# A change to a kernel

A Trainium2 kernel in raw Bass. Each change is traced through the code before it is run; then its result is given, and at the end why.

## The inputs

From the reference program:

~~~python
D_MODEL = 1024
BATCH = 1
SEQ = 512
DEPTH = 2
A_HEADS = 8
HEAD_DIM = 64
A_WIDTH = A_HEADS * HEAD_DIM
IDX_HEADS = 4
IDX_DIM = 64
TOPK_MAX = 256
Q_BLOCK = 128
ATTN_SCALE = HEAD_DIM ** -0.5
IDX_SCALE = (IDX_DIM ** -0.5) * (IDX_HEADS ** -0.5)
ROPE_THETA = 500000.0
ROT_DIM = HEAD_DIM // 4
B_HEADS = 4
B_DK = 32
B_DV = 64
B_KWIDTH = B_HEADS * B_DK
B_VWIDTH = B_HEADS * B_DV
GATE_RANK = 16
GATE_TAU = 16.0
CHUNK = 64
POOL_WINDOWS = (2, 4, 8, 16)
C_GROUPS = 4
C_GROUP_DIM = 64
C_WIDTH = C_GROUPS * C_GROUP_DIM
MIX_WIDTH = A_WIDTH + B_VWIDTH + C_WIDTH
SPLIT_SIZES = (
    A_WIDTH, A_WIDTH, A_WIDTH,
    IDX_HEADS * IDX_DIM, IDX_DIM, IDX_HEADS,
    B_KWIDTH, B_KWIDTH, B_VWIDTH, B_VWIDTH,
    GATE_RANK,
    C_WIDTH,
)
IN_WIDTH = sum(SPLIT_SIZES)
D_FF = 2816
CONV_WIDTH = 3
EPS = 1e-6
DEPTH_2 = 4
GRID_W = 64
CTX_LEN = 256
N_MIXERS = 3
MIX_WIDTH_2 = D_MODEL
A_HEADS_2 = 16
A_KV_HEADS = 4
A_GROUP = A_HEADS_2 // A_KV_HEADS
WIN_H = 8
WIN_W = 16
def setup_inputs(seed=0):
    out = dict(first_inputs(seed))
    for name, value in second_inputs(seed + 1).items():
        if name != "x":
            out[name + "_2"] = value
    return out
def setup_inputs(seed=0):
    import zlib
    import numpy as np
    out = dict(_drawn_inputs(seed))
    spreads = {}
    factors = {'b_gate': 8.0,
     'gla_norm_g': 5.83,
     'conv_b': 6.623,
     'final_norm_g': 2.865,
     'norm_g_2': 8.0,
     'ada_b_2': 7.922,
     'a_q_g_2': 8.0,
     'a_k_g_2': 8.0,
     'b_q_g_2': 8.0,
     'b_k_g_2': 8.0,
     'b_rpb_2': 8.0,
     'c_q_g_2': 8.0,
     'c_k_g_2': 8.0,
     'c_lam_q1_2': 64.0,
     'c_lam_k1_2': 64.0,
     'c_lam_q2_2': 7.657,
     'c_lam_k2_2': 8.0,
     'c_subln_g_2': 8.0}
    for name, (base, spread) in spreads.items():
        noise = np.random.default_rng([zlib.crc32(name.encode()), seed]).standard_normal(out[name].shape)
        drawn = base * np.exp(spread * noise) if base else spread * noise
        out[name] = __import__('jax').numpy.asarray(drawn.astype(out[name].dtype))
    for name, factor in factors.items():
        out[name] = (out[name] * factor).astype(out[name].dtype)
    return out
~~~

## The kernel

This version passes the check below. Parts that the changes do not touch are left out, as marked.

~~~python
from contextlib import ExitStack, contextmanager
import numpy as np
import concourse.bass as bass
from concourse import mybir
ALU = mybir.AluOpType
ACT = mybir.ActivationFunctionType
AX_X = mybir.AxisListType.X
F32 = mybir.dt.float32
F32R = mybir.dt.float32r
I32 = mybir.dt.int32
ds = bass.ds
P = 128
D = 1024
KD = D // P
S = 512
CTX = 256
N = S + CTX
# ... lines 18 to 36 left out
SWAPS = 4
# ... lines 38 to 43 left out
Q_WGU = Q_CB + FC
Q_POOL = Q_WGU + P
Q_ALL = Q_POOL + 2 * P
NEAR = 2 * P
# ... lines 48 to 54 stand in the diff
CONTEXT_GOES_ON = [i < LAYERS - 1 for i in range(LAYERS)]
LAMBDA_INIT = [0.8 - 0.6 * float(np.exp(-0.3 * i)) for i in range(LAYERS)]
NT = N // P
PAIRS2 = 8
K_TILES = [2, 8, 8]
GRID, ROWS = 64, S // 64
R_ADA, R_G, R_QG, R_KG, R_SUB, R_ALL = np.cumsum([0, 24, 8, 1, 1, 1]).tolist()
# ... lines 62 to 64 left out
    sems = [nc.alloc_semaphore(name=f"{name}_{at}") for name in names]
# ... lines 66 to 69 left out
def sbuf(nc, mem, name, shape, dtype=F32):
    return mem.enter_context(nc.sbuf_tensor(f"{name}_{nc.next_id()}", shape, dtype))
# ... lines 72 to 89 left out
LOADED = [f"loaded{i}" for i in range(RING)]
# ... lines 91 to 98 left out
def split_low(nc, pool, M, WS, pos, count, high, split, after=lambda j: None):
    after(0)
    for j in range(1, count):
        pool.wait_ge(high, j)
        nc.gpsimd.tensor_tensor(WS[j % 2][:, 1, :], M.W[:, (pos + j) % RING, :], WS[j % 2][:, 0, :],
                                ALU.subtract).then_inc(split, 1)
# ... lines 105 to 107 left out
def head_low(nc, M, slot):
    return nc.gpsimd.tensor_tensor(M.head[:, 1, :], M.W[:, slot % RING, :], M.head[:, 0, :], ALU.subtract)
def split_product(pe, out, a, b, start, stop):
    for n, (i, j) in enumerate(((0, 0), (0, 1), (1, 0))):
        last = pe.matmul(out, a(i), b(j), start=start and n == 0, stop=stop and n == 2)
    return last
def keep_running(pe, M, n, bank):
    for _ in range(n):
        pe.matmul(M.ps[:, bank, 256:512], M.const[:, C_ID:C_ID + P], M.const[:, 0:2 * P], start=True, stop=True)
def segments(n):
    return [(c, min(c + 512, n)) for c in range(0, n, 512)]
class SquareSum:
    SEMS = "squared", "squares_added", "summed", "rooted", "inverted"
    def __init__(self, nc, M, n, sq, added, sems):
        self.nc, self.M, self.n, self.sq, self.added = nc, M, n, sq, added
# ... lines 123 to 136 left out
    def sum_and_spread(self, pe):
        summed, rooted, inverted = self.ends
# ... lines 139 to 143 left out
        pe.wait_ge(inverted, 1)
        spread_root(pe, self.M, self.n)
    def root(self, act):
        summed, rooted, inverted = self.ends
        act.wait_ge(summed, 1)
        column_root(self.nc, self.M, self.n).then_inc(rooted, 1)
    def invert(self, dve):
        summed, rooted, inverted = self.ends
        dve.wait_ge(rooted, 1)
        self.nc.vector.reciprocal(self.M.rstd[:, 0:self.n // P], self.M.rstd[:, 0:self.n // P]).then_inc(inverted, 1)
def column_sums(pe, M, squares, bank, start, stop):
    for m in range(squares.shape[1] // P):
        last = pe.matmul(M.ps[:, bank + m, 0:1], squares[:, m * P:(m + 1) * P], M.const[:, C_ONE:C_ONE + 1],
# ... lines 157 to 161 left out
def spread_root(pe, M, n):
    for m in range(n // P):
        last = pe.matmul(root_columns(M, n)[:, m * P:(m + 1) * P], M.rstd[:, m:m + 1].broadcast_to([P, P]),
                         M.const[:, C_ID:C_ID + P], start=True, stop=True)
    return last
def root_columns(M, n):
    return M.ps[:, 7, 0:n] if n <= 512 else M.ps[:, 6:8, :].rearrange("p b n -> p (b n)")[:, 0:n]
def by_columns(ap):
    return ap.rearrange("p (r c) -> p c r", c=GRID)
def between_blocks(nc, M, ctx, pars, params2, const2, const2_dram):
# ... lines 172 to 186 stand in the diff
                sp.wait_ge(pars_loaded, 32)
                sp.wait_ge(moved, 16 * KD)
            @block.scalar
            def _(act):
                for k in range(KD):
# ... lines 192 to 195 left out
                    for c in range(2 * (k - 3), 2 * (k - 2)) if 3 <= k < 7 else ():
                        nc.scalar.activation(ctx_squares[:, c, :], M.xT[:, c, S:N], ACT.Square
                                             ).then_inc(ctx_squared, 1)
                act.wait_ge(added, 1)
                column_root(nc, M, N).then_inc(rooted, 1)
            @block.gpsimd
            def _(pool):
                def pair(x, k, done, summed):
                    pool.wait_ge(done, k + 2)
                    nc.gpsimd.tensor_tensor(x[:, k, :], x[:, k, :], x[:, k + 1, :], ALU.add).then_inc(summed, 1)
                for k in range(0, KD, 2):
                    pair(squares, k, squared, paired)
# ... lines 208 to 213 stand in the diff
                    pe.wait_ge(paired, i + 1)
                    last = column_sums(pe, M, squares[:, 2 * i, :], 0, i == 0, i == KD // 2 - 1)
                    for c in range(2 * (i - 2), 2 * (i - 1)) if i >= 2 else ():
                        pe.wait_ge(ctx_paired, c + 1)
                        last = column_sums(pe, M, ctx_squares[:, 2 * c, :], QT, c == 0, c == KD // 2 - 1)
                last.then_inc(added, 1)
                pe.wait_ge(inverted, 1)
                spread_root(pe, M, N)
            @block.vector
            def _(dve):
# ... lines 224 to 228 left out
                dve.wait_ge(pars_loaded, 32)
                nc.vector.tensor_scalar(pars[:, :, R_QG], pars[:, :, R_QG], HEAD ** -0.5, None, ALU.mult)
                modulate(nc, M, pars, 0, Chain(dve, vector_step))
                dve.wait_ge(rooted, 1)
                nc.vector.reciprocal(M.rstd[:], M.rstd[:]).then_inc(inverted, 1)
class NormedInput:
    SEMS = "scaled", "shifted", "input_high", "low_even", "low_odd"
    def __init__(self, nc, M, n, gains, shifts, h, sems):
        self.nc, self.M, self.n, self.gains, self.shifts, self.h = nc, M, n, gains, shifts, h
# ... lines 238 to 254 left out
    def make_low(self, engine, api, k):
        engine.wait_ge(self.high, k + 1)
        api.tensor_tensor(self.M.hs[:, 1, k, :self.n], self.h[:, k % 4, :self.n], self.M.hs[:, 0, k, :self.n],
                          ALU.subtract).then_inc(self.low[k % 2], 1)
# ... lines 259 to 267 left out
def start(nc, M, stream, x, const, const1, final_g, cond, positions, params):
# ... lines 269 to 273 left out
    with ExitStack() as mem:
# ... lines 275 to 277 left out
        with stage(nc, "head_split", "pos_loaded", "const_loaded", "cond_loaded", "ones_loaded", "rest_loaded", "vector_step",
                   "reduced", "squared", "eps_set", "paired", "summed", "rooted", "inverted",
                   *[f"x{i}_loaded" for i in range(4)]) as (block, sems):
            head_split, *sems = sems
            pos_loaded, const_loaded, cond_loaded, ones_loaded, rest_loaded, vector_step, reduced, squared = sems[:8]
            eps_set, paired, summed, rooted, inverted = sems[8:13]
            x_loaded = sems[13:]
            @block.sync
            def _(sp):
                for i in range(4):
                    sp.dma_start(M.xT[:, 2 * i:2 * i + 2, 0:S], x[:, 2 * i:2 * i + 2, :]).then_inc(x_loaded[i], 16)
                    if i == 0:
                        sp.dma_start(pos[:], positions.broadcast_to([P, S])).then_inc(pos_loaded, 16)
                        sp.dma_start(M.const1[:], const1).then_inc(const_loaded, 16)
                        sp.dma_start(M.const[:], const).then_inc(ones_loaded, 16)
# ... lines 293 to 299 left out
            def _(pe):
                pe.wait_ge(ones_loaded, 16)
# ... lines 302 to 304 left out
                for i, k in enumerate(range(KD // 2, KD, 2)):
# ... lines 306 to 308 left out
                pe.wait_ge(inverted, 1)
# ... lines 310 to 321 left out
            def _(dve):
                step = Chain(dve, vector_step)
# ... lines 324 to 328 left out
                step(nc.vector.tensor_scalar(turns[:], turns[:], magic, None, ALU.subtract))
# ... lines 330 to 337 left out
                dve.wait_ge(rooted, 1)
                nc.vector.reciprocal(M.rstd[:, 0:QT], M.rstd[:, 0:QT]).then_inc(inverted, 1)
            @block.scalar
            def _(act):
# ... lines 342 to 352 left out
                column_root(nc, M, S).then_inc(rooted, 1)
# ... lines 354 to 357 left out
def in_projection(nc, M, stream, first, pos, h):
# ... lines 359 to 362 left out
    with ExitStack() as mem:
# ... lines 364 to 372 left out
        with stage(nc, *LOADED, "high", "split", "multiplied", "evicted", "gates_copied", "act_copied", "cos_part",
                   "sin_part", "lead_cos", "turned", "logits_done", "relu_done", "relu_used", "wi_scaled", "scored",
                   "causal", "first_mask", "vector_step", *[f"swapped{i}" for i in range(SWAPS)],
                   "gate_done", "gate_biased", "log_step", "log_done", "decay_step", "eb_done", "kd_done", "kd_turned",
                   *NormedInput.SEMS
# ... lines 378 to 380 left out
            logits_done, relu_done, relu_used, wi_scaled, scored, causal, first_mask, vector_step = sems[10:18]
# ... lines 382 to 428 left out
            def _(pe):
# ... lines 430 to 436 left out
                def logits(m):
                    for u, (um, hd) in enumerate(units):
# ... lines 439 to 459 left out
                for n, t in enumerate(LATER_TILES):
# ... lines 461 to 476 left out
                for m in range(QT):
                    last = pe.transpose(M.ps[:, 3, m * P:(m + 1) * P], kd[:, m * P:(m + 1) * P],
                                        M.const[:, C_ID:C_ID + P])
# ... lines 480 to 537 left out
            def _(dve):
                def turn(n):
                    part, x = swap[:, n % SWAPS, :], M.prj[:, turned_tiles[n], :]
                    swap_landed(dve, n)
                    nc.vector.tensor_tensor(part, part, M.sin[:], ALU.mult).then_inc(sin_part, 1)
# ... lines 543 to 548 left out
                    nc.vector.tensor_tensor(x, x, part, ALU.add).then_inc(turned, 1)
# ... lines 550 to 556 left out
                for u, (m, hd) in enumerate(units):
                    dve.wait_ge(relu_done, u + 1)
                    n = (m + 1) * P
                    if hd == 0:
                        ins = nc.vector.tensor_scalar(score[:, m, 0:n], relu[:, u % 2, 0:n], wi[:, m, 0:1],
                                                      None, ALU.mult)
                    else:
                        ins = nc.vector.scalar_tensor_tensor(score[:, m, 0:n], relu[:, u % 2, 0:n],
                                                             wi[:, m, hd:hd + 1], score[:, m, 0:n],
                                                             ALU.mult, ALU.add)
                    ins.then_inc(relu_used, 1)
# ... lines 568 to 575 left out
                def steps(instruction_of):
                    nonlocal done
                    for m in tiles:
                        if done >= QT - 1:
                            dve.wait_ge(vector_step, done - QT + 2)
                        instruction_of(m).then_inc(vector_step, 1)
# ... lines 582 to 617 left out
                nc.vector.tensor_tensor(subs(soft[:]), last, subs(decay[:]), ALU.subtract).then_inc(decay_step, 1)
# ... lines 619 to 624 left out
def linear_stage(nc, M, stream, first, pos, n, consume, scratch=None, source=None, KC=KD,
                 out=None, next_par=None):
    slots = KD * KC // KD
    with nc.sbuf_tensor(f"WS_{nc.next_id()}", [P, 2, SLOT], F32R) as odd, stage(
            nc, *LOADED, "high", "split", "multiplied", "tile_taken", "source_high", "source_split",
            "stored", "par_loaded", *SquareSum.SEMS) as (block, sems):
# ... lines 631 to 694 left out
        def _(dve):
            if source is not None:
                for k in range(KC):
                    dve.wait_ge(source_high, k + 1)
                    nc.vector.tensor_tensor(M.hs[:, 1, k, 0:n], source[:, k, 0:n], M.hs[:, 0, k, 0:n],
                                            ALU.subtract).then_inc(source_split, 1)
# ... lines 701 to 709 left out
class Modulation:
    SEMS = (*LOADED, "row_done", "row_copied", "columns_done")
    def __init__(self, nc, M, row, index, stream, first, pos, sems, banks, columns):
        self.nc, self.M, self.index, self.stream, self.first, self.pos = nc, M, index, stream, first, pos
        self.loaded, (self.row_done, self.row_copied, self.columns_done) = sems[:RING], sems[RING:]
        self.banks, self.columns = banks, columns
        self.row = row
# ... lines 717 to 769 left out
class FarFactors:
    SEMS = "far_cleared", "far_diff", "far_exped", "far_done"
    def __init__(self, nc, M, mem):
        self.nc, self.M = nc, M
# ... lines 774 to 778 left out
    def differences(self, pool):
# ... lines 780 to 786 left out
        for a in range(1, BLOCKS):
            g.tensor_tensor(self.keys[:, a - 1, :, 0:a * R], ends[:, :, a - 1:a].broadcast_to([P, NSUB, a * R]),
                            decay[:, :, 0:a * R], ALU.subtract).then_inc(self.far_diff, 1)
# ... lines 790 to 806 left out
class MixedIn:
    SEMS = (*Modulation.SEMS, "pool_step", "pooled", "mixed", "mix_taken", *FarFactors.SEMS)
# ... lines 809 to 811 left out
        self.nc, self.M, self.far = nc, M, far
        self.modulation_at = index, stream, first, pos
        sb = lambda name, shape: sbuf(nc, mem, name, shape)
        self.row = sb("row", [P, 3 * D])
        self.u, self.v, self.w = sb("u", [P, 2, 16 + S]), sb("v", [P, 2, 16 + S]), sb("w", [P, 2, S])
    def use(self, sems):
        n = len(Modulation.SEMS)
        self.modulation = Modulation(self.nc, self.M, self.row, *self.modulation_at, sems[:n], (5,),
# ... lines 820 to 862 left out
    def __init__(self, nc, M, mem, n_queries, n_keys, q_tile, q_scale, k_tile, band=None):
        self.nc, self.n_keys, self.scale, self.band = nc, n_keys, q_scale, band
# ... lines 865 to 909 left out
class FirstRows:
    SEMS = "queries_high", "queries_low", "keys_high", "keys_low", "band_loaded", "windowed", "fronts_copied"
    def __init__(self, operands, q_cols, k_cols):
        self.o, self.band, self.q_cols, self.k_cols = operands, operands.band, q_cols, k_cols
# ... lines 914 to 941 left out
        for hd in range(2):
# ... lines 943 to 984 left out
def difference_attention(nc, M, W, operands, v_col, out, gate, minus):
# ... lines 986 to 991 left out
    with ExitStack() as mem:
# ... lines 993 to 1001 left out
        with stage(nc, "scored", "maxed", "exped", "inverted", "weight_known", "combined", "turned",
# ... lines 1003 to 1069 left out
            def _(act):
                for x in range(X + 6):
                    if 4 <= x < X + 4:
                        p, m = works[x - 4][1:3]
                        act.wait_ge(weighted, x - 3)
                        act.wait_ge(inverted, x - 3)
# ... lines 1076 to 1112 left out
            def _(dve):
                for x in range(X + 8):
                    if 1 <= x <= X:
                        y = x - 1
                        dve.wait_ge(exped, 2 * y + 2)
                        nc.vector.reciprocal(inv[:, 2 * y:2 * y + 2], total[:, 2 * y:2 * y + 2]).then_inc(inverted, 1)
                        dve.wait_ge(inverted, y + 1)
# ... lines 1120 to 1149 left out
        pairs = max(p for p, *_ in groups) + 1
        order = {(p, m): x for x, (_, p, m, *_) in enumerate(works)}
        per_pair = len(order) // pairs
        widths = per_pair * P
        with stage(nc, "vector_step", "mean_done", "rooted", "factor_done", "act_scaled", "dve_scaled", "out_turned",
                   "gated") as (block, sems):
            vector_step, mean_done, rooted, factor_done, act_scaled, dve_scaled, out_turned, gated = sems
# ... lines 1157 to 1159 left out
            def _(act):
                act.wait_ge(mean_done, 1)
                nc.scalar.activation(c1[:], c1[:], ACT.Sqrt).then_inc(rooted, 1)
                act.wait_ge(factor_done, 1)
                for p in range(pairs):
                    for t in range(half):
                        o = M.prj[:, p, t * P:(t + 1) * P]
                        ins = nc.scalar.activation(o, o, ACT.Copy, scale=column(p, t))
                    ins.then_inc(act_scaled, 1)
# ... lines 1169 to 1180 left out
            def _(dve):
# ... lines 1182 to 1190 left out
                dve.wait_ge(rooted, 1)
# ... lines 1192 to 1194 left out
                for q in range(pairs + 2):
                    if q < pairs:
                        for t in range(half, per_pair):
                            o = M.prj[:, q, t * P:(t + 1) * P]
                            ins = nc.vector.tensor_scalar(o, o, column(q, t), None, ALU.mult)
                        ins.then_inc(dve_scaled, 1)
# ... lines 1201 to 1205 left out
                    nc.vector.scalar_tensor_tensor(
                        out[:, p, 0:widths], M.ps[:, b:b + 2, :].rearrange("p b n -> p (b n)")[:, 0:widths], gate[1],
                        M.prj[:, gate[0] + p, 0:widths], ALU.mult, ALU.mult).then_inc(gated, 1)
# ... lines 1209 to 1212 left out
def attention_by_keys(nc, M, W, operands, v_col, out, gate=None, bias=None, side=None):
# ... lines 1214 to 1223 left out
    with ExitStack() as mem:
# ... lines 1225 to 1228 left out
        with stage(nc, "scored", "biased", "maxed", "exped", "inverted", "turned", "turn_copied",
                   "dve_turn_copied", "weighted", "gate_applied", "gated", "queries_high", "queries_low", "keys_high",
                   "keys_low", "band0_loaded", "band1_loaded", "windowed", "fronts_copied", *(side.SEMS if side else ())) as (block, sems):
# ... lines 1232 to 1270 left out
            def _(pe):
                for x in range(X + 2):
# ... lines 1273 to 1300 left out
                    if x >= 2:
# ... lines 1302 to 1314 left out
                        pe.wait_ge(inverted, y + 1)
# ... lines 1316 to 1362 left out
            def _(dve):
                def invert(y):
                    dve.wait_ge(exped, 2 * y + 2)
                    nc.vector.reciprocal(inv[:, 2 * y:2 * y + 2], total[:, 2 * y:2 * y + 2]).then_inc(inverted, 1)
                for x in range(X + 3):
                    if 1 <= x < X and not W.double(x):
                        invert(x - 1)
                    if x >= 3:
                        p, m = works[x - 3][1:3]
                        dve.wait_ge(weighted, x - 2)
                        for c, t, n in pieces(m):
                            dst, summed = out[:, p, t:t + n], M.ps[:, 7, c:c + n]
                            if gate is None:
                                ins = nc.vector.tensor_copy(dst, summed)
                            else:
                                ins = nc.vector.tensor_tensor(dst, summed, M.prj[:, gate[0] + p, t:t + n], ALU.mult)
                        ins.then_inc(gate_applied, 1)
                        dve.wait_ge(gate_applied, x - 2)
                        for c, t, n in pieces(m):
                            ins = nc.vector.tensor_tensor(out[:, p, t:t + n], out[:, p, t:t + n],
                                                          M.ps[:, 7, P + c:P + c + n], ALU.mult)
                        ins.then_inc(gated, 1)
# ... lines 1385 to 1420 left out
def gated_linear_attention(nc, M, far, index, stream, first, pos):
# ... lines 1422 to 1427 left out
    with ExitStack() as mem:
        sb = lambda name, shape: sbuf(nc, mem, name, shape)
        pair = sb("pair", [P, BLOCKS, R, NSUB, R])
        sums, after, fade = sb("sums", [P, S]), sb("after", [P, B_DV, NSUB]), sb("fade", [P, B_DV, NSUB])
        gained = sb("gained", [P, B_DV, NSUB])
        att = sb("att", [P, QT, B_H, P])
        row = sb("row", [P, 3 * D])
        sq, heads, rstd = sb("sq_o", [P, 2, S]), sb("heads", [P, 2, S]), sb("rstd_o", [P, 2, QT, 2])
        with stage(nc, "added", "gained_copied", "faded", "scanned", "cleared", "diff", "clamped", "exped", "times_k", "times_q",
                   "summed", "sums_copied", "att_summed", "att_copied", "out_done", "act_copied", "dve_copied", "squared",
                   "square_sum", "rooted", "inverted", "spread", "gated", "head_split",
                   *Modulation.SEMS) as (block_program, sems):
# ... lines 1440 to 1442 left out
            modulation = Modulation(nc, M, row, index, stream, first, pos, sems[24:], (6, 7), M.ps[:, 5, 0:6 * KD])
# ... lines 1444 to 1447 left out
            def _(pe):
# ... lines 1449 to 1527 left out
                pe.wait_ge(inverted, 1)
# ... lines 1529 to 1545 left out
            def _(act):
                rows = lambda g: modulation.copy_rows(act, range(g, g + 1))
# ... lines 1548 to 1580 left out
                nc.scalar.activation(rstd[:].rearrange("p i m x -> p (i m x)"), M.ps[:, 4, 0:4 * QT], ACT.Sqrt,
                                     bias=M.eps[:, 0:1], scale=1.0 / B_DV).then_inc(rooted, 1)
# ... lines 1583 to 1586 left out
            def _(dve):
# ... lines 1588 to 1593 left out
                for a in range(BLOCKS):
                    for i0, i1, n in wedges:
                        v.tensor_tensor(pair[:, a, i0:i1, :, 0:n], j_side(decay[:], a, i0, i1, n),
                                        i_side(decay[:], a, i0, i1, n), ALU.subtract).then_inc(diff, 1)
# ... lines 1598 to 1613 left out
                causal = const1[:, F_CAUS:F_CAUS + P].unsqueeze(1).broadcast_to([P, B_H, P])
# ... lines 1615 to 1625 left out
                dve.wait_ge(rooted, 1)
                v.reciprocal(rstd[:].rearrange("p i m x -> p (i m x)"), rstd[:].rearrange("p i m x -> p (i m x)")
                             ).then_inc(inverted, 1)
# ... lines 1629 to 1633 left out
def feed_forward(nc, M, stream, first, pos, gains, glu, consume, next_par):
    par = M.par
    with ExitStack() as mem:
# ... lines 1637 to 1641 left out
        with stage(nc, *LOADED, "high", "split", "multiplied", "a_copied", "tap", "silu_done", "b_taken",
                   "cleared", "glu_high", "glu_split", "tile_taken", "par_loaded", *NormedInput.SEMS,
                   *SquareSum.SEMS) as (block, sems):
# ... lines 1645 to 1648 left out
            squares = SquareSum(nc, M, S, cg[:, 0:2, :], cg[:, 2, :], sems[RING + 12 + len(NormedInput.SEMS):])
# ... lines 1650 to 1728 left out
            def _(dve):
# ... lines 1730 to 1735 left out
                for f in range(FC + 2):
                    if f >= 2:
                        dve.wait_ge(glu_high, f - 1)
                        nc.vector.tensor_tensor(glu[:, 1, f - 2, :], g[:, f % 2, :], glu[:, 0, f - 2, :],
                                                ALU.subtract).then_inc(glu_split, 1)
# ... lines 1741 to 1770 left out
def first_block(nc, M, stream, params):
    causal = lambda m: ((0, 0, (m + 1) * P),)
    with nc.Fori(0, DEPTH) as layer:
        base = layer * S_LAYER
        with ExitStack():
            half_stream = lambda name, chunks: nc.sbuf_tensor(f"{name}_{nc.next_id()}", [P, 2, chunks, S], F32R)
            with ExitStack() as mix:
# ... lines 1778 to 1790 left out
                with ExitStack() as sel:
# ... lines 1792 to 1795 left out
                    first_rows(nc, M, FirstRows(operands, (0, S), (0, S)))
# ... lines 1797 to 1810 left out
def modulate(nc, M, pars, i, step):
    par, mod = pars[:, i], M.mods[:, i]
    step(nc.vector.tensor_tensor(mod, mod, par[:, R_ADA:R_ADA + 3 * KD].unsqueeze(2).broadcast_to([P, 3 * KD, 2]),
# ... lines 1814 to 1818 left out
def values_projection(nc, M, stream, first, pos, gains, shifts, h):
# ... lines 1820 to 1823 left out
    with nc.sbuf_tensor(f"WS_{nc.next_id()}", [P, 2, SLOT], F32R) as odd, stage(
            nc, *LOADED, "high", "split", "multiplied", "copied",
            *NormedInput.SEMS) as (block, sems):
        WS = M.head, odd
        loaded, (high, split, multiplied, copied) = sems[:RING], sems[RING:RING + 4]
        normed = NormedInput(nc, M, N, gains, shifts, h, sems[RING + 4:])
# ... lines 1830 to 1868 left out
def tiles_projection(nc, M, stream, first, pos, widths, q_tiles, z_tile, rope, const2, modulate_next, rows_ahead=None,
                     map_weight=None):
    tiles = len(widths)
    gain = lambda t: M.par2[:, R_QG:R_QG + 1] if t < q_tiles else M.par2[:, R_KG:R_KG + 1]
    squares = M.prj[:, z_tile + 2:z_tile + 8, :]
# ... lines 1874 to 1880 stand in the diff
    pair_after = {z_tile + 2 + (i + 1) // 2: (2 * ((i + 1) // 2) - 1, 2 * ((i + 1) // 2)) for i in range(len(pairs) + 1)}
# ... lines 1882 to 1894 stand in the diff
        if map_weight:
            map_weight.use(sems[24:27])
        bank = lambda t: 2 * (t % 2)
        flat = lambda b, n: M.ps[:, b:b + 2, :].rearrange("p b n -> p (b n)")[:, 0:n]
        @block.sync
        def _(sp):
# ... lines 1901 to 1908 left out
            def wait_used(j):
                if rope and 0 <= j - 3 < z_tile:
# ... lines 1911 to 1916 left out
        def _(pool):
            def turn_cos(j):
                t = j - (2 if shared else 3)
                if rope and 0 <= t < z_tile:
# ... lines 1921 to 1926 stand in the diff
        @block.tensor
        def _(pe):
            def sum_rows(b):
                pe.wait_ge(squared, batches[b][-1] + 1)
                for i, (x, y) in enumerate(segments(N)):
                    for t in batches[b]:
                        if widths[t] > x:
                            u = t // 4
                            last = pe.matmul(M.ps[quarter(t), 4 + i, 0:y - x],
                                             const2[:, X_ROW + 30 - 2 * u:X_ROW + 62 - 2 * u],
                                             squares[:, t % 6, x:y], start=opens(t, x), stop=closes(t, x))
# ... lines 1938 to 1953 stand in the diff
                if t >= 2 + z_tile:
                    pe.wait_ge(gate_copied, t - 1 - z_tile)
                elif t >= 2:
                    pe.wait_ge(squared, t - 1)
                middle, end = pair_after.get(t, (-1, -1))
                for k in range(KD):
                    for i, (a, b) in enumerate(segments(widths[t])):
# ... lines 1961 to 1964 left out
                    if k == 3 and 0 <= middle < len(pairs):
                        spread_rows(middle)
                for b, batch in enumerate(batches):
                    if t == batch[-1] + 2:
                        sum_rows(b)
                if 0 <= end < len(pairs):
                    spread_rows(end)
        @block.scalar
        def _(act):
            for t in range(tiles):
                split_high(nc, act, M, WS, pos, t + 1, loaded, high, multiplied, KD)
                j, n = t - z_tile, widths[t]
# ... lines 1977 to 1981 left out
                if j == 2:
                    act.wait_ge(summed, len(batches))
                    for (a, b), used in zip(segments(N), (P, P if widths[0] == N else 2 * (z_tile - q_tiles) * 16)):
                        nc.scalar.activation(rows[0:used, a:b], M.ps[0:used, 4 + a // 512, 0:b - a], ACT.Sqrt,
                                             bias=M.eps[0:used, 0:1], scale=1.0 / HEAD).then_inc(rooted, 1)
                act.wait_ge(multiplied, KD * (t + 1))
                if t < z_tile:
# ... lines 1989 to 1994 left out
                if j < 2 and rope and shared:
                    act.wait_ge(turned, z_tile)
                if j == 7:
                    act.wait_ge(spread, len(pairs))
                nc.scalar.activation(M.prj[:, t, 0:n], flat(bank(t), n), ACT.Copy if j < 2 else ACT.Silu
                                     ).then_inc(gate_copied, 1)
                if j == 3:
                    act.wait_ge(gate_copied, 2)
                    z = M.prj[:, z_tile:z_tile + 2, 0:n]
                    nc.scalar.activation(z, z, ACT.Silu)
        @block.vector
        def _(dve):
            modulate_next(Chain(dve, modulated))
            if map_weight:
                map_weight.combine(dve)
            for t in range(z_tile if rope else 0):
                part, x = swap[:, t % 2, :], M.prj[:, t, 0:S]
                dve.wait_ge(swapped[t % 2], 64 * (t // 2 + 1))
                nc.vector.tensor_tensor(part, part, const2[:, X_SIN:X_SIN + S], ALU.mult).then_inc(sin_part, 1)
                dve.wait_ge(sin_part, t + 1)
                dve.wait_ge(cos_part, t + 1)
                nc.vector.tensor_tensor(x, x, part, ALU.add).then_inc(turned, 1)
# ... lines 2017 to 2024 stand in the diff
                dve.wait_ge(spread, i + 1)
                for n, t in enumerate(pair):
                    x = M.prj[:, t, 0:widths[t]]
                    nc.vector.tensor_tensor(x, x, flat(4 + 2 * n, widths[t]), ALU.mult).then_inc(normed, 1)
class MapWeight:
    SEMS = "lam_loaded", "lam_step", "exp_done"
    def __init__(self, nc, M, mem, lams, lambda_init, par):
        self.nc, self.M, self.lams, self.lambda_init, self.par = nc, M, lams, lambda_init, par
# ... lines 2033 to 2036 left out
    def load(self, sp):
        sp.dma_start(self.lam[:].rearrange("p i j n -> p (i j n)"), self.lams.broadcast_to([P, 4 * HEAD])
# ... lines 2039 to 2042 left out
    def combine(self, dve):
        v, M = self.nc.vector, self.M
# ... lines 2045 to 2049 left out
        step(v.tensor_tensor(M.minus[:], self.dots[:, 1:2], self.dots[:, 0:1], ALU.subtract))
        step(v.tensor_scalar(M.minus[:], M.minus[:], self.lambda_init, None, ALU.subtract))
        v.tensor_scalar(M.sub_gain[:], self.par[:, R_SUB:R_SUB + 1], 1.0 - self.lambda_init, None, ALU.mult)
def first_rows(nc, M, rows):
    band = rows.band
    with stage(nc, *FirstRows.SEMS) as (block, sems):
        rows.use(sems)
        if band:
            @block.sync
            def _(sp):
                rows.load(sp)
        @block.tensor
        def _(pe):
            keep_running(pe, M, 14 if band else 5, 0)
        @block.gpsimd
        def _(pool):
            rows.key_low(pool)
            if band:
                rows.copy_fronts(pool)
                rows.add_windows(pool)
        @block.scalar
        def _(act):
            rows.highs(act)
        @block.vector
        def _(dve):
            rows.query_low(dve)
def second_block(nc, M, stream, first, ctx, params2, const2_dram, bias_dram, lams, out):
    at = first
    latent = lambda m: (2 * m, ((0, 0, S), (S, S, CTX)), None)
    context = lambda m: (2 * m, ((S, 0, CTX),), None)
# ... lines 2080 to 2085 stand in the diff
        between_blocks(nc, M, ctx, pars, params2, const2, const2_dram)
        for i, kind in enumerate(KINDS):
            M.par2 = pars[:, i]
            go_on = CONTEXT_GOES_ON[i]
            n_out = N if go_on else S
            M.mod = M.mods[:, i]
            k_tiles = K_TILES[kind]
            z_tile = PAIRS2 + k_tiles
            with ExitStack() as mix:
                M.prj = sbuf(nc, mix, "prj", [P, z_tile + KD, N])
                M.v_width = P * k_tiles
                M.vtok = sbuf(nc, mix, "vtok", [P, NT, M.v_width])
                hs = lambda: nc.sbuf_tensor(f"hs_{nc.next_id()}", [P, 2, KD, N], F32R)
                if kind == 0:
# ... lines 2100 to 2106 stand in the diff
                if ahead:
                    operands = new_operands()
                    rows = FirstRows(operands, (0, S), (0, N))
                with ExitStack() as project:
                    last = KINDS.index(2)
                    weight = MapWeight(nc, M, project, lams, LAMBDA_INIT[last], pars[:, last]) if i == 0 else None
                    M.hs = sbuf(nc, project, "hs", [P, 2, KD, N], F32R)
# ... lines 2114 to 2116 left out
                    tiles_projection(nc, M, stream, at, at % RING, [n_out] * PAIRS2 + [N] * k_tiles + [n_out] * KD,
                                     PAIRS2, z_tile, kind != 1, const2,
                                     lambda step: i + 1 < LAYERS and modulate(nc, M, pars, i + 1, step),
                                     rows if ahead else None, weight)
                    at += z_tile + KD
                tiles = [latent(m) for m in range(QT)]
                if kind == 1:
                    context_keys = (S, NEAR, CTX)
                    tiles = ([(2 * m + 1, ((m * P, 0, NEAR), context_keys), (0, 0, NEAR)) for m in range(QT - 1)] +
                             [("edges", ((0, 0, P), (S - P, P, P), context_keys), (0, 0, NEAR))])
                groups = [(p, (0, S), (0, N), tiles) for p in range(PAIRS2)]
                if go_on:
                    groups += [(p, (S, N), (S, N), [context(m) for m in range(QT, NT)]) for p in range(PAIRS2)]
                works = Works(groups, (lambda p: p // 4) if kind == 0 else None)
# ... lines 2131 to 2133 left out
                if not ahead:
                    first_rows(nc, M, FirstRows(operands, (0, S), (0, N)))
                z = M.prj[:, z_tile:z_tile + KD, :]
                if kind == 2:
                    difference_attention(nc, M, works, operands, v_col, z, (z_tile, M.sub_gain[:, 0:1]), M.minus)
                else:
                    bias_at = lambda s, m, hd: operands.band_at[:, s, hd, NEAR * (m == "edges"):NEAR * (m == "edges") + NEAR]
                    attention_by_keys(nc, M, works, operands, v_col, z, gate=(z_tile, 1.0), bias=bias_at)
                operands_mem.close()
                def consume(v, t, psum):
                    for s, (a, b) in enumerate(segments(n_out)):
# ... lines 2145 to 2151 left out
def program(nc, x, positions, stream, params, const, const1, final_g, cond, ctx, params2, const2, bias_band,
            lams, out):
    with ExitStack() as mem:
        sb = lambda *spec: sbuf(nc, mem, *spec)
        M = Memory()
        M.xT = sb("xT", [P, KD, N])
        M.W = sb("W", [P, RING, SLOT])
        M.head = sb("head", [P, 2, SLOT], F32R)
        M.const = sb("const", [P, C_ALL])
        M.eps, M.fg, M.rstd = sb("eps", [P, 1]), sb("fg", [P, KD]), sb("rstd", [P, NT])
        M.mods = sb("mods", [P, LAYERS, 3 * KD, 2])
        M.ps = mem.enter_context(nc.psum_tensor("ps", [P, 8, 512], F32))
        with ExitStack() as one:
# ... lines 2165 to 2168 left out
            start(nc, M, stream, x, const, const1, final_g, cond, positions, params)
            first_block(nc, M, stream, params)
        second_block(nc, M, stream, DEPTH * S_LAYER, ctx, params2, const2, bias_band, lams, out)
def near_columns(edges):
    q, k = np.arange(P) // ROWS, np.arange(NEAR) // ROWS
    return ((q + GRID - 8) % GRID, k + 32 * (k >= 16)) if edges else (q + 8, k)
def constants():
    c, f, x = (np.zeros((P, n), np.float32) for n in (C_ALL, F_ALL, X_ALL))
    i = np.arange(P)
    c[i, C_ID + i] = 1
# ... lines 2179 to 2193 left out
    ang = pos * freq[i % 16][:, None]
    x[:, X_COS:X_COS + S] = np.cos(ang)
    x[:, X_SIN:X_SIN + S] = np.where((i % 64 < 32)[:, None], -np.sin(ang), np.sin(ang))
    for e in range(2):
        q_col, k_col = near_columns(e)
# ... lines 2199 to 2204 stand in the diff
    return w.reshape(k // P, P, n // P, P).transpose(2, 0, 1, 3).reshape(-1, KD, P, P).transpose(
        0, 2, 1, 3).reshape(-1, P, SLOT)
def wide_slots(w, cols):
    k, n = w.shape
# ... lines 2209 to 2215 left out
def first_stream(w_in, ada_w, w_out, w_up, w_down):
    parts = []
    off = np.cumsum([0, 512, 512, 512, 256, 64, 4, 128, 128, 256, 256, 16, 256])
# ... lines 2219 to 2245 left out
def second_stream(w_ins, w_outs):
    parts = []
    for i, kind in enumerate(KINDS):
        w_in, w_out = w_ins[kind][i // 3], w_outs[kind][i // 3]
        kv = K_TILES[kind] * P
        q, k, v, z = np.split(w_in, [D, D + kv, D + 2 * kv], 1)
        if kind == 0:
# ... lines 2253 to 2257 left out
def second_params(ada_b, norm_g, q_gs, k_gs, sub_g):
    par = np.zeros((LAYERS, P, R_ALL), np.float32)
    for i, kind in enumerate(KINDS):
        par[i, :, R_ADA:R_ADA + 24] = columns(ada_b[i])
        par[i, :, R_G:R_G + KD] = columns(norm_g[i])
        par[i, :, R_QG] = np.concatenate([halves_first(q_gs[kind][i // 3], 0)] * 2)
        par[i, :, R_KG] = np.concatenate([halves_first(k_gs[kind][i // 3], 0)] * 2)
        if kind == 2:
            par[i, :, R_SUB] = sub_g[i // 3]
    return par
def bias_bands(rpb):
    wide = np.zeros((16, 2 * ROWS - 1, 2 * GRID - 1), rpb.dtype)
    wide[:, :, 48:79] = rpb
    row = np.arange(NEAR)[None, :] % ROWS - np.arange(P)[:, None] % ROWS + ROWS - 1
    kinds = []
    for e in range(2):
        q_col, k_col = near_columns(e)
        kinds.append(wide[:, row, k_col[None, :] - q_col[:, None] + GRID - 1])
    v = np.stack(kinds, 2)
    return v.reshape(PAIRS2, 2, P, 2 * NEAR).transpose(0, 2, 1, 3).reshape(PAIRS2, P, -1)
# ... lines 2278 to 2292 left out
def kernel(**inputs):
    import concourse.bacc as bacc
    from concourse.bass_utils import run_bass_kernel_spmd
    a = {k: np.asarray(v) for k, v in inputs.items()}
    const, const1, const2 = constants()
    rows = lambda v: np.ascontiguousarray(v.T.reshape(KD, P, -1).transpose(1, 0, 2))
    arrays = {
        "x": rows(a["x"][0]),
# ... lines 2301 to 2307 left out
        "const": const,
        "const1": const1,
        "final_g": np.ascontiguousarray(columns(a["final_norm_g"])),
        "cond": rows(padded(np.stack([a["c_2"][0], a["c_ctx_2"]], 1), P // 4).T),
        "ctx": rows(a["ctx_2"][0]),
        "params2": second_params(a["ada_b_2"], a["norm_g_2"], [a[f"{k}_q_g_2"] for k in "abc"],
                                 [a[f"{k}_k_g_2"] for k in "abc"], a["c_subln_g_2"]),
        "const2": const2,
# ... lines 2316 to 2322 stand in the diff
    program(nc, *args, out)
    r = run_bass_kernel_spmd(nc, [{f"in_{n}_dram": v for n, v in arrays.items()}], core_ids=[0]
                             ).results[0]["out_dram"]
    r = r.transpose(1, 0, 2).reshape(D, GRID, ROWS).transpose(2, 1, 0)
    return np.ascontiguousarray(r.reshape(S, D))[None]
~~~

## The check

Each version is built for the chip and then run in the instruction-level simulator with its race detector on. The run must end, and the outputs must be finite and agree with the reference within bounds. A version can fail by a data race, a semaphore race, a deadlock, NaN or inf, wrong values, a read of memory that it has not written, or a refusal by the build. The simulator fills memory that was never written with NaN and refuses most reads of bytes that still belong to an earlier tile.

## Change 1, to the kernel above

~~~diff
--- before.py
+++ after.py
@@ -48,7 +48,7 @@
 C_ID, C_ONE, C_ALL = 0, P, 2 * P
 F_SUM, F_CAUS, F_INV, F_RST, F_CNT, F_B64, F_PICK, F_ALL = np.cumsum(
     [0, P + SUB, P, 1, S, 2 * S, P, 2]).tolist()
-X_COS, X_SIN, X_ROW, X_WIN, X_ALL = np.cumsum([0, S, S, 64, 2 * NEAR]).tolist()
+X_COS, X_SIN, X_ROW, X_WIN, X_SPREAD, X_ALL = np.cumsum([0, S, S, 64, 2 * NEAR, 4 * P]).tolist()
 LAYERS = 4
 assert LAYERS == 2 * DEPTH
 KINDS = [i % 3 for i in range(LAYERS)]
@@ -172,15 +172,18 @@
     with ExitStack() as mem:
         turned = sbuf(nc, mem, "turned", [P, KD, S])
         squares, ctx_squares = sbuf(nc, mem, "squares", [P, KD, S]), sbuf(nc, mem, "ctx_squares", [P, KD, CTX])
+        ones_at = sbuf(nc, mem, "ones_at", [P, 4, P])
         with stage(nc, "scaled", "moved", "squared", "paired", "added", "ctx_loaded", "ctx_squared", "ctx_paired",
-                   "pars_loaded", "rooted", "inverted", "vector_step") as (block, sems):
+                   "pars_loaded", "rooted", "inverted", "vector_step", "ones_loaded") as (block, sems):
             (scaled, moved, squared, paired, added, ctx_loaded, ctx_squared, ctx_paired, pars_loaded, rooted, inverted,
-             vector_step) = sems
+             vector_step, ones_loaded) = sems
             @block.sync
             def _(sp):
                 sp.dma_start(M.xT[:, :, S:N], ctx).then_inc(ctx_loaded, 16)
                 sp.dma_start(pars[:], params2.rearrange("l p n -> p l n")).then_inc(pars_loaded, 16)
                 sp.dma_start(const2[:], const2_dram[:, 0:X_WIN]).then_inc(pars_loaded, 16)
+                sp.dma_start(ones_at[:].rearrange("p v n -> p (v n)"), const2_dram[:, X_SPREAD:X_ALL]
+                             ).then_inc(ones_loaded, 16)
                 for k in range(KD):
                     sp.wait_ge(scaled, k + 1)
                     sp.dma_start(M.xT[:, k, 0:S], turned[:, k, :]).then_inc(moved, 16)
@@ -208,6 +211,8 @@
                     if k >= 4:
                         pair(ctx_squares, 2 * k - 8, ctx_squared, ctx_paired)
                         pair(ctx_squares, 2 * k - 6, ctx_squared, ctx_paired)
+                pool.wait_ge(ones_loaded, 16)
+                nc.gpsimd.tensor_copy(M.spreads[:], ones_at[:])
             @block.tensor
             def _(pe):
                 for i in range(KD // 2):
@@ -1874,7 +1879,6 @@
     rows = M.prj[:, z_tile + 7, :]
     batches = [range(t, min(t + 4, z_tile)) for t in range(0, z_tile, 4)]
     pairs = [(t, t + 1) for t in range(0, z_tile, 2)]
-    row = lambda t: P // 4 * (t % 4) + 2 * (t // 4)
     quarter = lambda t: slice(P // 4 * (t % 4), P // 4 * (t % 4) + P // 4)
     opens = lambda t, a: t < 4 or widths[t - 4] <= a
     closes = lambda t, a: t + 4 >= z_tile
@@ -1882,13 +1886,15 @@
     with ExitStack() as mem, stage(
             nc, *LOADED, "high", "split", "multiplied", "evicted", "squared", "summed", "rooted", "inverted", "spread",
             "normed", "gate_copied", "even_swapped", "odd_swapped", "cos_part", "sin_part", "turned",
-            "modulated", *FirstRows.SEMS, *MapWeight.SEMS) as (block, sems):
+            "modulated", *FirstRows.SEMS, *MapWeight.SEMS, "front_high", "back_high", "rows_split") as (block, sems):
         WS = M.head, sbuf(nc, mem, "WS", [P, 2, SLOT], F32R)
+        row_parts = sbuf(nc, mem, "row_parts", [P, 2, N], F32R)
         shared = z_tile == 2 * PAIRS2
         swap = M.prj[:, z_tile:z_tile + 2, 0:S] if shared else sbuf(nc, mem, "swap", [P, 2, S])
         loaded, sems = sems[:RING], sems[RING:]
         high, split, multiplied, evicted, squared, summed, rooted, inverted, spread, normed, gate_copied = sems[:11]
         swapped, (cos_part, sin_part, turned, modulated) = sems[11:13], sems[13:17]
+        front_high, back_high, rows_split = sems[27:30]
         rows_at = z_tile + 6
         if rows_ahead:
             rows_ahead.use(sems[17:24])
@@ -1921,6 +1927,12 @@
                     pool.wait_ge(swapped[t % 2], 64 * (t // 2 + 1))
                     nc.gpsimd.tensor_tensor(M.prj[:, t, 0:S], M.prj[:, t, 0:S], const2[:, X_COS:X_COS + S],
                                             ALU.mult).then_inc(cos_part, 1)
+                if j == z_tile + 3:
+                    pool.wait_ge(inverted, 1)
+                    nc.gpsimd.tensor_copy(row_parts[:, 0, 0:S], rows[:, 0:S]).then_inc(front_high, 1)
+                    pool.wait_ge(front_high, 1)
+                    nc.gpsimd.tensor_tensor(row_parts[:, 1, 0:S], rows[:, 0:S], row_parts[:, 0, 0:S], ALU.subtract
+                                            ).then_inc(rows_split, 1)
                 if rows_ahead and j == rows_at:
                     rows_ahead.lows(pool)
             split_low(nc, pool, M, WS, pos, tiles + 1, high, split, turn_cos)
@@ -1938,16 +1950,15 @@
                 last.then_inc(summed, 1)
             def spread_rows(i):
                 if i == 0:
-                    pe.wait_ge(inverted, 1)
+                    pe.wait_ge(rows_split, 2)
                 else:
                     pe.wait_ge(normed, 2 * i)
                 for s, (x, y) in enumerate(segments(N)):
-                    for n, t in enumerate(pairs[i]):
-                        for hd in range(2) if widths[t] > x else ():
-                            r = row(t) + hd
-                            last = pe.matmul(M.ps[64 * hd:64 * hd + 64, 4 + 2 * n + s, 0:y - x],
-                                             M.const[quarter(t), C_ID + r:C_ID + r + 1].broadcast_to([P // 4, 64]),
-                                             rows[quarter(t), x:y], start=True, stop=True)
+                    for part in range(2):
+                        for n, t in enumerate(pairs[i]):
+                            if widths[t] > x:
+                                last = pe.matmul(M.ps[:, 4 + 2 * n + s, 0:y - x], M.spreads[quarter(t), t // 4, :],
+                                                 row_parts[quarter(t), part, x:y], start=part == 0, stop=part == 1)
                 last.then_inc(spread, 1)
             for t in range(tiles):
                 split_ready(pe, split, t)
@@ -2017,8 +2028,12 @@
             dve.wait_ge(rooted, 2)
             for a, b in segments(N):
                 used = P if a == 0 or widths[0] == N else 2 * (z_tile - q_tiles) * 16
-                ins = nc.vector.reciprocal(rows[0:used, a:b], rows[0:used, a:b])
-            ins.then_inc(inverted, 1)
+                nc.vector.reciprocal(rows[0:used, a:b], rows[0:used, a:b]).then_inc(inverted, 1)
+            dve.wait_ge(inverted, 2)
+            nc.vector.tensor_copy(row_parts[0:used, 0, S:N], rows[0:used, S:N]).then_inc(back_high, 1)
+            dve.wait_ge(back_high, 1)
+            nc.vector.tensor_tensor(row_parts[0:used, 1, S:N], rows[0:used, S:N], row_parts[0:used, 0, S:N], ALU.subtract
+                                    ).then_inc(rows_split, 1)
             if rope:
                 dve.wait_ge(turned, z_tile)
             for i, pair in enumerate(pairs):
@@ -2080,6 +2095,7 @@
     with ExitStack() as two:
         sb = lambda name, shape: sbuf(nc, two, name, shape)
         const2 = M.const2 = sb("const2", [P, X_WIN])
+        M.spreads = sbuf(nc, two, "spreads", [P, 4, P], F32R)
         pars = sb("par2", [P, LAYERS, R_ALL])
         M.gain, M.shift = sb("gain", [P, 2, KD]), sb("shift", [P, 2, KD])
         M.minus, M.sub_gain = sb("minus", [P, 1]), sb("sub_gain", [P, 1])
@@ -2100,7 +2116,7 @@
                     k_tile, v_col = (lambda t: PAIRS2 + t // 4), (lambda t: t // 4 * P)
                 else:
                     k_tile, v_col = (lambda t: PAIRS2 + t), (lambda t: t * P)
-                band = (bias_dram, const2_dram[:, X_WIN:X_ALL]) if kind == 1 else None
+                band = (bias_dram, const2_dram[:, X_WIN:X_SPREAD]) if kind == 1 else None
                 operands_mem = mix.enter_context(ExitStack())
                 ahead = kind == 0
                 new_operands = lambda: RowOperands(nc, M, operands_mem, n_out, N, 0, 1.0, k_tile, band)
@@ -2199,6 +2215,8 @@
         start = np.clip(q_col - 8, 0, GRID - 16)[:, None]
         x[:, X_WIN + e * NEAR:X_WIN + (e + 1) * NEAR] = np.where((k_col >= start) & (k_col < start + 16), 0, -BIG)
     x[i, X_ROW + 30 + i // 64] = 1
+    for v in range(4):
+        x[:, X_SPREAD + v * P:X_SPREAD + (v + 1) * P] = i[:, None] % 32 == 2 * v + i // 64
     return c, f, x
 def tile_slots(w):
     k, n = w.shape
@@ -2316,7 +2334,7 @@
         "bias_band": np.ascontiguousarray(bias_bands(a["b_rpb_2"][0])),
         "lams": np.concatenate([a[f"c_lam_{k}_2"][0] for k in ("q1", "k1", "q2", "k2")])[None],
     }
-    nc = bacc.Bacc("TRN2", target_bir_lowering=False, num_devices=1)
+    nc = bacc.Bacc("TRN2", target_bir_lowering=False, num_devices=1, dynamic_dma_scratch_size=1024)
     args = [nc.dram_tensor(f"in_{n}_dram", v.shape, mybir.dt.from_np(v.dtype), kind="ExternalInput").ap()
             for n, v in arrays.items()]
     out = nc.dram_tensor("out_dram", (P, KD, S), F32, kind="ExternalOutput").ap()
~~~

### Trace

1. Hunks in order.
 - Constants: adds `X_SPREAD`, 4·P columns wide, before `X_ALL`.
 - `between_blocks`: adds `ones_at` [P,4,P], semaphore `ones_loaded`, one SP DMA and one Pool copy into `M.spreads`.
 - `tiles_projection` setup: drops `row`; adds `front_high`, `back_high`, `rows_split` and `row_parts` [P,2,N] F32R.
 - Pool hook at `j == z_tile + 3`: splits columns 0:S of `rows`.
 - `spread_rows`: waits `rows_split` 2 and issues two-part F32R matmuls into banks 4 to 7.
 - DVE: two `inverted` increments, then a split of columns S:N.
 - `second_block`: adds `M.spreads`; the band slice now ends at `X_SPREAD`.
 - `constants`: fills the selector. `kernel`: sets `dynamic_dma_scratch_size=1024`.

2. Column offsets. The cumsum over [0,512,512,64,512,512] gives X_COS 0, X_SIN 512, X_ROW 1024, X_WIN 1088, X_SPREAD 1600, X_ALL 2112. That is six names for six values. The SBUF `const2` keeps X_WIN columns and its DMA reads `0:X_WIN`. The band slice 1088:1600 is still 512 wide. The new DMA reads 1600:2112, 512 columns, and `ones_at` flattened has 4·128 = 512. Shapes agree.

3. Selector values. For column c of variant v, row i holds 1 when `i % 32 == 2v + c//64`. The removed code chose row 32·(t%4) + 2·(t//4) + hd for output partitions 64·hd onward. For t=9: quarter(9) is 32:64 and v=2, so local rows 4 and 5 go to halves 0 and 1, absolute rows 36 and 37. The old formula gives 32+4 and 32+5. For t=15: quarter 96:128, v=3, local rows 6 and 7, again equal. The largest t//4 is 3, inside four variants.

4. Who writes `M.spreads` before PE reads it? Pool runs `pool.wait_ge(ones_loaded, 16)` and then the copy. `ones_loaded` has one DMA, so 16 means it has landed. The copy carries no increment, so its order to PE rests on the end of the stage, whose lines are left out. A later stage uses `M.sub_gain`, which is also written without an increment; that alone does not prove it. The copy is Pool's last instruction in the block, and the tiles stage comes after a values-projection stage for every layer. Pool itself must do much work there before PE's read near tile z_tile+2. `split` increments come from Pool's later instructions on the same partition lanes.

5. Semaphore indices. After RING names: 11 through `gate_copied`, 2 swapped, 4 through `modulated`, total 17; FirstRows has 7 (17:24), MapWeight 3 (24:27), the new ones 27:30. In `between_blocks` 13 names are unpacked from 13.

6. Can PE and Pool wait on each other? `pair_after` for i=0 has key z_tile+2 and value (-1, 0), so spread 0 is issued after tile z_tile+2's products. PE then waits for `rows_split` 2. Pool's share comes in the hook for j = z_tile+3, whose call lies in left-out lines; `turn_cos` is passed as `after`. Pool's split of that j needs `high` z_tile+3. ACT makes it in `split_high(..., t + 1, ...)` at t = z_tile+2, before the Sqrt of `j == 2`. So PE's former wait on `inverted` already depended on that split_high. The weight buffer has two halves, so it needs tile z_tile+1 finished, which is behind PE.

7. Does DVE reach `inverted` without Pool passing the hook? The last `turn_cos` rotation is t = z_tile-1, at j = z_tile+2 (or z_tile+1 when shared), earlier than z_tile+3 on Pool. DVE's rotation loop therefore ends. `summed` is complete from PE's t = z_tile+1, since the last batch ends at z_tile-1. ACT roots both segments, `rooted` reaches 2, DVE inverts, and Pool and DVE each add one to `rows_split`. No cycle appears. With kind 1 the rotations vanish; j = 19 lies below the count of 25.

8. Is any wait ambiguous? `inverted` is raised twice, in DVE's strict FIFO. Value 1 means columns 0:S, which is all that Pool reads; value 2 means both. `rows_split` has two incrementing engines, but the only wait asks for the total of 2, so neither order can satisfy it early. `front_high` and `back_high` have one increment each.

9. Same-engine hazards. The Trainium skill's Vector engine page warns that its pipeline flush does not make a read after write safe. DVE waits `inverted` 2 before its copy and `back_high` before its subtraction. Pool waits `front_high` between copy and subtraction. Front and back are disjoint columns, so DVE's second reciprocal does not touch what Pool reads.

10. Does PE read unwritten bytes of `row_parts`? Pool writes all 128 partitions of 0:512. DVE writes `0:used` of 512:768, with `used` left from the final loop pass. In layer 3, z_tile=10 and `used` = 2·2·16 = 64; only t=8 and 9 are wider than 512, in quarters 0:32 and 32:64. Exactly those 64 partitions are read. In other layers `used` is 128. K is now all 32 rows, so a NaN in an unselected row would spread; however `X_ROW+30-2u : +62-2u` gives 32 output columns, so unused rows sum to 0, Sqrt gives the root of eps, and the reciprocal is finite.

11. PSUM. Part 0 with `start` goes to banks 4+s and 6+s for the two tiles, then part 1 adds to each. The PSUM page says that `first_mm` clears only its own bank and quadrants. The two tiles of a pair have different row tiles and different banks, both parts of a tile share one row tile, and the next pair waits `normed` 2·i. ACT's Sqrt reads of banks 4 and 5 finish before `rows_split` via `rooted` and `inverted`.

12. Reuse of `rows`, prj[z_tile+7]: ACT overwrites it at j==7 after `spread` len(pairs). Spread follows `rows_split`, hence both engines' reads. The gate copies for j=2 to 6 use other tiles.

13. Operands. Pool touches SBUF only. Both matmul operands are F32R, written by instructions with F32R output; moving widths are 512 and 256. High plus low against exact 0 and 1 recovers the rows closely.

14. Space. New in the tiles stage: 2 KiB for spreads plus 2·768·4 = 6 KiB, 8 KiB together. RING is not printed, so the total cannot be formed. If scratch drops from the 16 KiB reserve to 1024 bytes, 15 KiB are gained against 8 KiB, so whatever fitted before fits. All printed DMAs are on SP, which do not use that software descriptor ring; any Pool DMA in left-out lines is unknown.

15. Forecast: no fault is met. The riskiest new access is PE's read of `row_parts`, filled by two engines; `pe.wait_ge(rows_split, 2)` closes it. The remaining doubts are the smaller scratch and the hidden end of the stage. A pass is expected.

Verdict before the run: it passes the check (chance of passing: 84 in 100).

### Result

The version passed the check. It also gave the right result on a Trainium2 chip.

## Why change 1 passed

A near version failed with a semaphore race:

~~~text
SemaphoreRace: DVE (I-9508) increments semaphore 131:rows_high_8184 from 1 to 2 and is not ordered after Pool (I-8340)'s wait for it >= 1, which can be met by Pool (I-8338) (incremented it to 1) and also by this update: on hardware the wait may pass after either.
~~~

From that version to this one:

~~~diff
--- before.py
+++ after.py
@@ -1887,5 +1887,5 @@
             nc, *LOADED, "high", "split", "multiplied", "evicted", "squared", "summed", "rooted", "inverted", "spread",
             "normed", "gate_copied", "even_swapped", "odd_swapped", "cos_part", "sin_part", "turned",
-            "modulated", *FirstRows.SEMS, *MapWeight.SEMS, "rows_high", "rows_split") as (block, sems):
+            "modulated", *FirstRows.SEMS, *MapWeight.SEMS, "front_high", "back_high", "rows_split") as (block, sems):
         WS = M.head, sbuf(nc, mem, "WS", [P, 2, SLOT], F32R)
         row_parts = sbuf(nc, mem, "row_parts", [P, 2, N], F32R)
@@ -1895,5 +1895,5 @@
         high, split, multiplied, evicted, squared, summed, rooted, inverted, spread, normed, gate_copied = sems[:11]
         swapped, (cos_part, sin_part, turned, modulated) = sems[11:13], sems[13:17]
-        rows_high, rows_split = sems[27:29]
+        front_high, back_high, rows_split = sems[27:30]
         rows_at = z_tile + 6
         if rows_ahead:
@@ -1930,6 +1930,6 @@
                 if j == z_tile + 3:
                     pool.wait_ge(inverted, 1)
-                    nc.gpsimd.tensor_copy(row_parts[:, 0, 0:S], rows[:, 0:S]).then_inc(rows_high, 1)
-                    pool.wait_ge(rows_high, 1)
+                    nc.gpsimd.tensor_copy(row_parts[:, 0, 0:S], rows[:, 0:S]).then_inc(front_high, 1)
+                    pool.wait_ge(front_high, 1)
                     nc.gpsimd.tensor_tensor(row_parts[:, 1, 0:S], rows[:, 0:S], row_parts[:, 0, 0:S], ALU.subtract
                                             ).then_inc(rows_split, 1)
@@ -2031,6 +2031,6 @@
                 nc.vector.reciprocal(rows[0:used, a:b], rows[0:used, a:b]).then_inc(inverted, 1)
             dve.wait_ge(inverted, 2)
-            nc.vector.tensor_copy(row_parts[0:used, 0, S:N], rows[0:used, S:N]).then_inc(rows_high, 1)
-            dve.wait_ge(rows_high, 2)
+            nc.vector.tensor_copy(row_parts[0:used, 0, S:N], rows[0:used, S:N]).then_inc(back_high, 1)
+            dve.wait_ge(back_high, 1)
             nc.vector.tensor_tensor(row_parts[0:used, 1, S:N], rows[0:used, S:N], row_parts[0:used, 0, S:N], ALU.subtract
                                     ).then_inc(rows_split, 1)
~~~

The easiest place to break is the split of `rows` by two engines at once. Pool handles columns 0:S and DVE columns S:N, and each must wait for its own high copy before subtracting.

Here each half has its own counter: Pool waits `pool.wait_ge(front_high, 1)` and DVE waits `dve.wait_ge(back_high, 1)`, and only one instruction raises each. The shared `rows_split` is safe because its printed wait, `pe.wait_ge(rows_split, 2)`, asks for the full total.

The near version put both copies on `rows_high`. Pool waited for 1 after its own copy, yet DVE's copy raised the same semaphore, and nothing ordered DVE's increment after Pool's wait or after Pool's own increment. The message names this pair: DVE (I-9508) and Pool's wait (I-8340), which Pool (I-8338) could also meet. DVE's increment alone could have released Pool's subtraction before Pool's copy completed.

The deciding rule is this: where one increment is meant to meet a wait, any other increment that could also meet it must be ordered after that wait or after the increment meant to meet it. Whether the near version would give wrong data on a chip is not run. Both Pool instructions cover the same partitions, so each Q7 core reads back its own share. The Trainium skill's GPSIMD page warns of reads from a different core.

The trace in hindsight. The forecast was right. Step 8 decided it: one increment each on `front_high` and `back_high`, and a wait for the full total on `rows_split`. Step 9 closed the read after write on both engines.

One word of step 10 is false: in "K is now all 32 rows" the "now" claims a change, but the removed matmuls also contracted over the 32 rows of `rows[quarter(t), x:y]`, so a NaN in an unselected row would have spread before as well. The step's conclusion stands.

Step 4 rested on left-out lines for the end of the stage and for "a values-projection stage for every layer". Step 6 rested on left-out lines for where the hook runs and for "The weight buffer has two halves, so it needs tile z_tile+1 finished". The pass shows that the build fits with the smaller scratch and that the simulator found no race or deadlock there; the chip run gave the right result.

To carry over. When work is divided between two engines, check each semaphore that both raise: a wait below the full total can be met by the other engine's increment, unless that increment is ordered after the wait or after the increments the wait counts, so without such an order give each engine's own hand-over its own counter.
